# A change to a kernel

A Trainium2 kernel in Tile for eight cores. Each change is traced through the code before it is run; then its result is given, and at the end why.

## The inputs

From the reference program:

~~~python
D_MODEL = 1024
BATCH = 1
SEQ = 1024
DEPTH = 1
GRID_W = 64
CTX_LEN = 256
HEAD_DIM = 128
N_Q_HEADS = 8
N_KV_HEADS = 2
Q_PER_KV = N_Q_HEADS // N_KV_HEADS
Q_BLOCK = 128
ROPE_THETA = 10000.0
GLA_HEADS = 4
GLA_DK = D_MODEL // (2 * GLA_HEADS)
GLA_DV = D_MODEL // GLA_HEADS
GLA_GATE_RANK = 16
GLA_GATE_NORM = 16.0
GLA_CHUNK = 64
D_FF = 4 * D_MODEL
EPS = 1e-6
IN_SIZES = (
    N_KV_HEADS * HEAD_DIM,
    N_KV_HEADS * HEAD_DIM,
    GLA_HEADS * GLA_DK,
    GLA_HEADS * GLA_DV,
    GLA_GATE_RANK,
    GLA_GATE_RANK,
    N_Q_HEADS * HEAD_DIM,
    GLA_HEADS * GLA_DK,
    GLA_HEADS * GLA_DV,
    D_MODEL,
    D_MODEL,
)
N_CTX_GROUPS = 6
D_IN = int(sum(IN_SIZES))
IN_OFFSETS = tuple(int(o) for o in np.cumsum(IN_SIZES)[:-1])
CTX_COLS = int(sum(IN_SIZES[:N_CTX_GROUPS]))
kernel_name = 'hybrid_gqa_gla_dit_layer'
_drawn_inputs = setup_float32
def setup_float32(seed: int = 0) -> dict:
    key = jax.random.key(0)
    ks = jax.random.split(key, 24)
    f32 = jnp.float32
    def nrm(k, shape, scale=1.0):
        return jax.random.normal(k, shape, f32) * scale
    L, D = DEPTH, D_MODEL
    return {
        'x': nrm(ks[0], (BATCH, SEQ, D)),
        'c': nrm(ks[1], (BATCH, D)),
        'ctx': nrm(ks[2], (BATCH, CTX_LEN, D)),
        'c_ctx': nrm(ks[3], (D,)),
        'w_ada': nrm(ks[4], (L, D, 6 * D), 0.5 * D ** -0.5),
        'b_ada': nrm(ks[5], (L, 6 * D), 0.02),
        'norm1': 1.0 + nrm(ks[6], (L, D), 0.02),
        'w_in': nrm(ks[7], (L, D, D_IN), D ** -0.5),
        'q_norm': 1.0 + nrm(ks[8], (L, HEAD_DIM), 0.02),
        'k_norm': 1.0 + nrm(ks[9], (L, HEAD_DIM), 0.02),
        'w_gk_fwd': nrm(ks[10], (L, GLA_GATE_RANK, GLA_HEADS * GLA_DK), GLA_GATE_RANK ** -0.5),
        'b_gk_fwd': nrm(ks[11], (L, GLA_HEADS * GLA_DK), 0.1),
        'w_gk_bwd': nrm(ks[12], (L, GLA_GATE_RANK, GLA_HEADS * GLA_DK), GLA_GATE_RANK ** -0.5),
        'b_gk_bwd': nrm(ks[13], (L, GLA_HEADS * GLA_DK), 0.1),
        'gla_norm': 1.0 + nrm(ks[14], (L, GLA_DV), 0.02),
        'w_br_attn': nrm(ks[15], (L, N_Q_HEADS * HEAD_DIM, D), (N_Q_HEADS * HEAD_DIM) ** -0.5),
        'w_br_gla': nrm(ks[16], (L, GLA_HEADS * GLA_DV, D), (GLA_HEADS * GLA_DV) ** -0.5),
        'w_out': nrm(ks[17], (L, D, D), D ** -0.5),
        'norm2': 1.0 + nrm(ks[18], (L, D), 0.02),
        'w_mlp1': nrm(ks[19], (L, D, D_FF), D ** -0.5),
        'w_mlp2': nrm(ks[20], (L, D_FF, D), D_FF ** -0.5),
    }
def setup_float32(seed=0):
    import zlib
    import numpy as np
    out = dict(_drawn_inputs(seed))
    spreads = {}
    factors = {'ctx': 5.289,
     'c_ctx': 4.573,
     'norm1': 8.0,
     'q_norm': 32.884,
     'k_norm': 29.904,
     'w_gk_fwd': 3.789,
     'b_gk_fwd': 8.0,
     'w_gk_bwd': 4.127,
     'b_gk_bwd': 8.0,
     'gla_norm': 21.574,
     'norm2': 17.989}
    for name, (base, spread) in spreads.items():
        noise = np.random.default_rng([zlib.crc32(name.encode()), seed]).standard_normal(out[name].shape)
        drawn = base * np.exp(spread * noise) if base else spread * noise
        out[name] = jnp.asarray(drawn.astype(out[name].dtype))
    for name, factor in factors.items():
        out[name] = (out[name] * factor).astype(out[name].dtype)
    return out
def setup_inputs():
    return {k: jnp.asarray(v).astype(jnp.bfloat16) for k, v in setup_float32(0).items()}
~~~

## The kernel

This version passes the check below. Parts that the changes do not touch are left out, as marked.

~~~python
import numpy as np
import ml_dtypes
from concourse import mybir
import concourse.bass as bass
BF = mybir.dt.bfloat16
F32 = mybir.dt.float32
U8 = mybir.dt.uint8
AF = mybir.ActivationFunctionType
ALU = mybir.AluOpType
AX = mybir.AxisListType
ALL = ("core_a", "core_b", "hbm")
GROUPS = [list(range(8))]
EPS = 1e-6
MEM_LIMIT = 186 * 1024
def input_shard_spec():
    return {"x": (None, ALL, None), "ctx": (None, ALL, None)}
def gate_matrices():
    n = 128
    t = np.arange(n)
    m = np.zeros((5, n, n), np.float32)
    s = -1.0 / 16.0
# ... lines 22 to 37 left out
def diag_masks():
# ... lines 39 to 43 left out
    out = np.stack([np.tile(f, (1, 4)), np.tile(b, (1, 4))], axis=1)
# ... lines 45 to 52 left out
def kernel(tc, ins, outs):
    nc = tc.nc
    out = outs[0]
    pid = nc.sync.partition_id()
# ... lines 57 to 62 left out
    w_in = ins["w_in"][0]
    w_ada = ins["w_ada"][0]
    b_ada = ins["b_ada"][0]
    ctxs = []
    def pool(**kw):
        p = tc.tile_pool(**kw)
        ctxs.append(p)
        return p.__enter__()
    mem = pool(name="mem", bufs=1)
    wk = pool(name="wk", bufs=2)
    placed = []
    class Planner:
        def tile(self, shape, dtype, name, life=(0, 99)):
            n = 4 if dtype == F32 else (1 if dtype == U8 else 2)
            for d in shape[1:]:
                n *= d
            n = (n + 31) // 32 * 32
            busy = sorted((o, o + m) for o, m, a, b in placed if a <= life[1] and life[0] <= b)
            gaps, at = [], 0
            for lo, hi in busy + [(MEM_LIMIT, MEM_LIMIT)]:
                if at + n <= lo:
                    gaps.append((at, lo))
                at = max(at, hi)
            assert gaps, name
            off = gaps[-1][1] - n if life[1] - life[0] >= 4 else gaps[0][0]
            placed.append((off, n, life[0], life[1]))
            return mem.tile(shape, dtype, name=name, offset=off)
    sb = Planner()
    ps = pool(name="ps", bufs=3, space=bass.MemoryType.PSUM)
    turn = [0]
    def bank(dtype=F32, tag=None):
        if tag is None:
            tag = ("gla", "att", "gla", "att", "gla")[turn[0] % 5]
            turn[0] += 1
        return ps.tile([128, 512 if dtype == F32 else 1024], dtype, name="bank", tag=tag, bufs=3 if tag == "gla" else 2)
    def bank3():
        return ps.tile([128, 1536], F32, name="pS", tag="pS", bufs=1)
    dma = nc.sync.dma_start
    V, A, T, P = nc.vector, nc.scalar, nc.tensor, nc.gpsimd
    def kview(ap):
        return ap.rearrange("(k p) c -> p k c", p=128)
    def after(ld, deps):
        for g_ in deps:
            tc.add_manual_dep(ld.ins, g_.ins.name, mybir.DependencyInfo(mybir.DependencyClass.Sync, mybir.DependencyReason.DATA), reason="after the early exchanges")
    gh = pid // 2
    x_own = sb.tile([128, 1024], BF, name="x_own")
    dma(out=x_own[:], in_=ins["x"][0])
    rows = sb.tile([16, 128], BF, name="rows", life=(0, 0))
    A.dma_start(out=rows[0:8, :], in_=ins["c"][0].rearrange("(k p) -> k p", p=128))
    A.dma_start(out=rows[8:16, :], in_=ins["c_ctx"].rearrange("(k p) -> k p", p=128))
    ident = sb.tile([128, 128], BF, name="ident")
    P.dma_start(out=ident[:], in_=id_d[:])
    wad1 = sb.tile([128, 8, 256], BF, name="wad1", life=(0, 0))
    dma(out=wad1[:], in_=kview(w_ada[:, bass.ds(pid * 256, 256)]))
    rowsb = sb.tile([10, 128], BF, name="rowsb", life=(0, 0))
    dma(out=rowsb[0:2, :], in_=b_ada[bass.ds(pid * 256, 256)].rearrange("(b p) -> b p", p=128))
    dma(out=rowsb[2:10, :], in_=ins["norm1"][0].rearrange("(k p) -> k p", p=128))
    wlr = sb.tile([128, 8, 32], BF, name="wlr", life=(0, 1))
    with nc.allow_non_contiguous_dma(reason="small"):
        dma(out=wlr[:], in_=kview(w_in[:, 2048:2080]))
    wkv = sb.tile([128, 8, 512], BF, name="wkv", life=(0, 1))
    wkv_v = kview(w_in[:, 0:512])
    for i in range(2):
# ... lines 126 to 132 stand in the diff
        v = kview(src)
        step = kt // parts
        for q_ in range(parts):
            after(dma(out=t[:, q_ * step : (q_ + 1) * step, :], in_=v[:, q_ * step : (q_ + 1) * step, :]), gate_on)
        return t
    mh = sb.tile([128, 8], F32, name="mh")
    P.memset(mh[:], -0.5)
    ph_ = sb.tile([128, 8], F32, name="ph_")
    P.memset(ph_[:], 0.5)
    def rsqrt_(o, i, eps=EPS):
        p, n = o.shape[0], o.shape[1]
        P.tensor_scalar(out=o, in0=i, scalar1=eps, scalar2=None, op0=ALU.add)
        P.tensor_tensor(out=o, in0=o, in1=mh[0:p, 0:n], op=ALU.pow)
# ... lines 146 to 166 left out
    kvx = sb.tile([128, 8, 320], BF, name="kvx", life=(0, 5))
    hxf = [h[:].rearrange("p r k t -> p r (k t)") for h in hx]
    ex = Exchanges([mods[:], hxf[0], hxf[1], lr[:], kvx[:], hc[:]])
    junk = sb.tile([128, 1024], BF, name="junk", life=(0, 1))
    ssx = sb.tile([128, 2], F32, name="ssx", life=(0, 1))
    rx = sb.tile([128, 2], F32, name="rx", life=(0, 1))
    xn = sb.tile([128, 1024], BF, name="xn", life=(0, 0))
    cn = sb.tile([32, 1024], BF, name="cn", life=(0, 1))
    xT_own = sb.tile([128, 2, 4, 128], BF, name="xT_own", life=(0, 1))
# ... lines 176 to 182 stand in the diff
    ssk = sb.tile([128, 4], F32, name="ssk", life=(0, 1))
    wgk = sb.tile([128, 256], BF, name="wgk", life=(0, 1))
    P.memset(lr_own[:], 0.0)
    P.memset(lr_own[32:33, :], 1.0)
    P.memset(ssk[:], 1.0)
    P.memset(wgk[:], 0.0)
    early = tc.manual_schedule(engines={mybir.EngineType.PE, mybir.EngineType.DVE, mybir.EngineType.Activation, mybir.EngineType.Pool})
    early.__enter__()
    A.activation(out=junk[:], in_=x_own[:], func=AF.Square, scale=1.0 / 32.0, accum_out=ssx[:, 0:1])
    prw = bank(BF)
    T.transpose(prw[:, 0:16], rows[:], ident[0:16, 0:16])
    prb = bank(BF)
    T.transpose(prb[:, 0:10], rowsb[:], ident[0:10, 0:10])
    A.activation(out=th[:], in_=prw[:, 0:16], func=AF.Tanh, scale=0.5)
    rsqrt_(rx[:, 0:1], ssx[:, 0:1])
    V.scalar_tensor_tensor(out=s2[:].rearrange("p k s -> p s k"), in0=th[:].rearrange("p (s k) -> p s k", s=2), scalar=1.0,
                           in1=prw[:, 0:16].rearrange("p (s k) -> p s k", s=2), op0=ALU.add, op1=ALU.mult)
# ... lines 200 to 202 left out
    for b in range(2):
        for k in range(8):
            T.matmul(pm[:, b * 2 : b * 2 + 2], lhsT=wad1[:, k, b * 128 : (b + 1) * 128], rhs=s2[:, k, :], start=(k == 0), stop=(k == 7))
    for b in range(2):
        V.tensor_scalar(out=mod_own[:, b, :], in0=pm[:, 2 * b : 2 * b + 2], scalar1=0.5, scalar2=cols[:, b : b + 1], op0=ALU.mult, op1=ALU.add)
    ex.gather(mods[:], mod_own[:].rearrange("p a b -> p (a b)"))
    for g in range(2):
        px = bank(BF)
        for k in range(4):
            T.transpose(px[:, k * 128 : (k + 1) * 128], xn[:, (4 * g + k) * 128 : (4 * g + k + 1) * 128], ident[:])
        if g == 0:
            got_xT = [V.tensor_copy(xT_own[:, g].rearrange("p k t -> p (k t)"), px[:, 0:512])]
        else:
            A.copy(out=xT_own[:, g].rearrange("p k t -> p (k t)"), in_=px[:, 0:512])
        ex.gather(hxf[g], xT_own[:, g].rearrange("p k t -> p (k t)"))
    def load(out_, in_, deps=got_xT):
        after(dma(out=out_, in_=in_), deps)
    gqk = sb.tile([128, 2, 128], BF, name="gqk", life=(0, 1))
    load(gqk[:, 1, :], ins["k_norm"].broadcast_to([128, 128]))
    ropek = sb.tile([128, 2, 64], F32, name="ropek", life=(0, 1))
    load(ropek[:], rope_d[bass.ds(pid, 1)].rearrange("o p c d -> p (o c) d"))
    load(wgk[0:16, 0:128], ins["w_gk_fwd"][0][:, bass.ds(gh * 128, 128)])
    load(wgk[16:32, 128:256], ins["w_gk_bwd"][0][:, bass.ds(gh * 128, 128)])
    load(wgk[32:33, 0:128], ins["b_gk_fwd"][:, bass.ds(gh * 128, 128)])
    load(wgk[32:33, 128:256], ins["b_gk_bwd"][:, bass.ds(gh * 128, 128)])
    wC = sb.tile([128, 8, 384], BF, name="wC", life=(0, 2))
    for i, off in enumerate((512 + gh * 128, 1024 + pid * 128, 2080 + pid * 128)):
        load(wC[:, :, i * 128 : (i + 1) * 128], kview(w_in[:, bass.ds(off, 128)]))
    load(gqk[:, 0, :], ins["q_norm"].broadcast_to([128, 128]))
    gm = sb.tile([128, 2, 5, 128], BF, name="gm", life=(1, 1))
    load(gm[:], gm_d[:])
    ropeq = sb.tile([128, 2, 8, 64], F32, name="ropeq", life=(1, 1))
# ... lines 235 to 241 stand in the diff
    for i in range(2):
        V.scalar_tensor_tensor(out=sc[:, :, i], in0=mv[:, 1, :, i], scalar=1.0, in1=cols[:, 2:10], op0=ALU.add, op1=ALU.mult)
    def modulate(dst, src, a, b, E):
        if E is A:
            A.activation(out=dst, in_=src, func=AF.Identity, scale=a, bias=b)
        else:
            E.tensor_scalar(out=dst, in0=src, scalar1=a, scalar2=b, op0=ALU.mult, op1=ALU.add)
# ... lines 249 to 259 left out
    def gain_tables(E, tab, raw, n, g):
# ... lines 261 to 263 left out
        gneg = wk.tile([128, 2, 32], F32, name="gneg", bufs=1)
        E.tensor_scalar(out=gneg[:], in0=gv_[:, :, 1, :], scalar1=-1.0, scalar2=None, op0=ALU.mult)
        for h in range(2):
            E.tensor_tensor(out=tv[:, :, 0, :, h, :], in0=rv[:, :, 0], in1=gv_[:, :, h, :].unsqueeze(1).to_broadcast([128, n, 2, 32]), op=ALU.mult)
            E.tensor_tensor(out=tv[:, :, 1, :, h, :], in0=rv[:, :, 1], in1=(gneg[:] if h == 0 else gv_[:, :, 0, :]).unsqueeze(1).to_broadcast([128, n, 2, 32]), op=ALU.mult)
    def rope(src, tab):
        tv = tab[:, 1, :].rearrange("p (a h f) -> p a h f", a=2, h=2)
        sv = src.rearrange("p (a h f) -> p a h f", a=2, h=2)
        t1 = wk.tile([128, 128], F32, name="rope1", bufs=1)
        t2 = wk.tile([128, 128], F32, name="rope2", bufs=1)
        t2v = t2[:].rearrange("p (a h f) -> p a h f", a=2, h=2)
        V.tensor_tensor(out=t1[:], in0=src, in1=tab[:, 0, :], op=ALU.mult)
        for h in range(2):
            V.tensor_tensor(out=t2v[:, :, h, :], in0=sv[:, :, 1 - h, :], in1=tv[:, :, h, :], op=ALU.mult)
        return t1, t2
# ... lines 279 to 288 left out
    A.activation(out=junk[0:32, :], in_=c_own[:], func=AF.Square, scale=1.0 / 32.0, accum_out=ssx[0:32, 1:2])
# ... lines 290 to 292 left out
    for k in range(8):
        T.transpose(pc[:, k * 32 : (k + 1) * 32], cn[:, k * 128 : (k + 1) * 128], ident[0:32, 0:32])
    for h in range(2):
        A.activation(out=junk[:, 0:128], in_=pkv[:, h * 128 : (h + 1) * 128], func=AF.Square, scale=128.0**-0.5, accum_out=ssk[:, h : h + 1])
    rsqrt_(rk[:, 0:2], ssk[:, 0:2])
    A.copy(out=cT_own[:].rearrange("p k t -> p (k t)"), in_=pc[:, 0:256])
# ... lines 299 to 312 left out
    for h in range(2):
        A.copy(out=kvs[:, 4 * h : 4 * h + 4, 192:320], in_=pkv[:, 256 + h * 128 : 256 + (h + 1) * 128].unsqueeze(1).to_broadcast([128, 4, 128]))
    gain_tables(V, tabk[:], ropek[:].unsqueeze(1), 1, gqk[:, 1, :])
    modulate_x(2, V)
    modulate_x(3, A)
    for h in range(2):
        A.activation(out=junk[0:32, 0:128], in_=pkc[0:32, h * 128 : (h + 1) * 128], func=AF.Square, scale=128.0**-0.5, accum_out=ssk[0:32, 2 + h : 3 + h])
# ... lines 320 to 322 left out
    modulate_x(6, P)
    A.copy(out=kco[:, 2:4, :].rearrange("p h d -> p (h d)"), in_=pkc[0:32, 256:512])
    modulate_x(5, V)
    for h in range(2):
        t1, t2 = rope(pkv[:, h * 128 : (h + 1) * 128], tabk[:, 0])
        V.tensor_tensor(out=t1[:], in0=t1[:], in1=t2[:], op=ALU.add)
        V.tensor_scalar_mul(kro[:, h, :], t1[:], rk[:, h : h + 1])
        V.scalar_tensor_tensor(out=kco[:, h, :], in0=pkc[0:32, h * 128 : (h + 1) * 128], scalar=rk[0:32, 2 + h : 3 + h], in1=gqk[0:32, 1, :], op0=ALU.mult, op1=ALU.mult)
    sp = sb.tile([128, 10, 256], BF, name="sp", life=(1, 1))
    lrc = sb.tile([128, 8, 32], BF, name="lrc", life=(1, 1))
    A.copy(out=lrc[:], in_=lr[:, :, 128:160])
    lrcv = lrc[:].rearrange("p r t -> p (r t)")
    pgs = [(bank3(), range(6)), (bank(F32, "att"), range(6, 8)), (bank(F32, "att"), range(8, 10))]
    for pg, ts in pgs:
# ... lines 337 to 339 left out
    for pg, ts in pgs:
        A.activation(out=sp[:, ts[0] : ts[-1] + 1, :].rearrange("p t e -> p (t e)"), in_=pg[:, 0 : len(ts) * 256], func=AF.Softplus, scale=-1.0)
    ssq = sb.tile([128, 8], F32, name="ssq", life=(1, 1))
    qT = sb.tile([128, 8, 128], BF, name="qT", life=(1, 5))
    kT = sb.tile([128, 8, 128], BF, name="kT", life=(1, 4))
    gqT = sb.tile([128, 8, 128], BF, name="gqT", life=(1, 4))
    kvt = sb.tile([128, 10, 256], BF, name="kvt", life=(1, 4))
    ktok, vtok = kvt[:, :, 0:128], kvt[:, :, 128:256]
    rq = sb.tile([128, 8], F32, name="rq", life=(1, 5))
    nrq = sb.tile([128, 8], F32, name="nrq", life=(1, 5))
    etot = sb.tile([128, 2, 10], F32, name="etot", life=(1, 4))
    ek = sb.tile([128, 10, 2, 128], BF, name="ek", life=(1, 4))
# ... lines 352 to 355 left out
    kTc = sb.tile([128, 2, 8, 32], BF, name="kTc", life=(1, 5))
    sqj = sb.tile([128, 128], BF, name="sqj", life=(1, 2))
    def xmm(t):
        pp = bank(F32, "gla")
        for k in range(8):
            T.matmul(pp[:, 0:384], lhsT=hxt(t, k), rhs=wC[:, k, :], start=(k == 0), stop=(k == 7))
        return pp
    def total_decay():
        pe = bank(F32, "att")
        for d in range(2):
            last = 127 if d == 0 else 0
            for t in range(10):
                T.matmul(pe[:, d * 10 + t : d * 10 + t + 1], lhsT=sp[:, t, d * 128 : (d + 1) * 128], rhs=gm[:, d, 0, last : last + 1], start=True, stop=True)
        A.activation(out=etot[:].rearrange("p d t -> p (d t)"), in_=pe[:, 0:20], func=AF.Exp)
    def key_decay(t0, n):
        pk = bank3()
        for t in range(t0, t0 + n):
            for d in range(2):
                o = ((t - t0) * 2 + d) * 128
                T.matmul(pk[:, o : o + 128], lhsT=gm[:, d, 4, :], rhs=sp[:, t, d * 128 : (d + 1) * 128], start=True, stop=True)
        A.activation(out=ek[:, t0 : t0 + n].rearrange("p t d e -> p (t d e)"), in_=pk[:, 0 : n * 256], func=AF.Exp)
    pps = [xmm(0)]
    key_decay(0, 6)
    pkt = bank(BF, "gla")
    for h in range(2):
        o = h * 192
        T.transpose(pkt[:, o : o + 128], kro[:, h, :], ident[:])
        T.transpose(pkt[:, o + 128 : o + 160], kco[:, h, :], ident[0:32, 0:32])
        T.transpose(pkt[:, o + 160 : o + 192], kco[:, 2 + h, :], ident[0:32, 0:32])
    for h in range(2):
        got_kv = [V.tensor_copy(kvs[:, 4 * h : 4 * h + 4, 0:192], pkt[:, h * 192 : (h + 1) * 192].unsqueeze(1).to_broadcast([128, 4, 192]))]
    ex.scatter(kvx[:], kvs[:].rearrange("p s f -> p (s f)"))
# ... lines 388 to 390 left out
    for i, off in enumerate((3104 + gh * 128, 3616 + pid * 128)):
        load(wgq[:, :, i * 128 : (i + 1) * 128], kview(w_in[:, bass.ds(off, 128)]), got_kv)
    dmask = sb.tile([128, 2, 512], U8, name="dmask", life=(1, 4))
    load(dmask[:], dm_d[:], got_kv)
    def inner_decay(b):
# ... lines 396 to 400 left out
        A.activation(out=E[g][d][:, :, i : i + 2, :].rearrange("p a i t -> p i a t"), in_=pev, func=AF.Exp)
        A.activation(out=En[g][d][:, i : i + 2, :], in_=pev[:, :, 1, :], func=AF.Exp, scale=-1.0)
    def gla_query(n):
        pq = bank(F32, "gla")
        for k in range(8):
            T.matmul(pq[:], lhsT=wgq[:, k, 0:128], rhs=hxn(n, k), start=(k == 0), stop=(k == 7))
        V.tensor_scalar(out=gqT[:, 4 * n : 4 * n + 4, :].rearrange("p t d -> p (t d)"), in0=pq[:], scalar1=128.0**-0.5, scalar2=None, op0=ALU.mult)
    pqts, qros = [], []
    def turn_pair(p):
        if p % 2 == 0:
            pqts.append(bank(BF, "att"))
        pqt, qro = pqts[-1], qros[p]
        for j in range(2):
            i = 2 * (p % 2) + j
            T.transpose(pqt[:, i * 128 : (i + 1) * 128], qro[:, j, :], ident[:])
            T.transpose(pqt[:, (4 + i) * 128 : (5 + i) * 128], ktok[:, 2 * p + j, :], ident[:])
        if p % 2:
            g4 = slice(2 * p - 2, 2 * p + 2)
            A.copy(out=qT[:, g4, :].rearrange("p t d -> p (t d)"), in_=pqt[:, 0:512])
            V.tensor_copy(kT[:, g4, :].rearrange("p t d -> p (t d)"), pqt[:, 512:1024])
    def query_norm(n):
        g4 = slice(4 * n, 4 * n + 4)
        rsqrt_(rq[:, g4], ssq[:, g4])
        P.tensor_scalar(out=nrq[:, g4], in0=rq[:, g4], scalar1=-(128.0**-0.5), scalar2=None, op0=ALU.mult)
        P.tensor_scalar(out=rq[:, g4], in0=rq[:, g4], scalar1=128.0**-0.5, scalar2=None, op0=ALU.mult)
    def gated_levels(g, d):
        gs = slice(4 * g, 4 * g + 4)
        P.tensor_tensor(out=kLs[g][d][:], in0=E[g][d][:, 2:4], in1=kT[:, gs].unsqueeze(1).to_broadcast([128, 2, 4, 128]), op=ALU.mult)
    def gated_keys(g, d):
        en = En[g][d]
        V.scalar_tensor_tensor(out=en[:], in0=en[:], scalar=1e37, in1=kT[:, 4 * g : 4 * g + 4], op0=ALU.min, op1=ALU.mult)
    def gated_queries(g, d):
        gs = slice(4 * g, 4 * g + 4)
        e = E[g][d]
        V.scalar_tensor_tensor(out=e[:, 1], in0=e[:, 1], scalar=1e37, in1=gqT[:, gs], op0=ALU.min, op1=ALU.mult)
        V.tensor_tensor(out=e[:, 2:4], in0=e[:, 2:4], in1=gqT[:, gs].unsqueeze(1).to_broadcast([128, 2, 4, 128]), op=ALU.mult)
    def gated_carry(g, d):
        e = E[g][d]
        P.tensor_tensor(out=e[:, 0], in0=e[:, 0], in1=gqT[:, 4 * g : 4 * g + 4], op=ALU.mult)
    def decay_keys(t, E_):
        E_.tensor_tensor(out=ek[:, t], in0=ek[:, t], in1=ktok[:, t, :].unsqueeze(1).to_broadcast([128, 2, 128]), op=ALU.mult)
    ats = [sb.tile([128, 8, 128], BF, name=f"at{d}", life=(1, 4)) for d in range(2)]
    for at in ats:
        P.memset(at[:], 0.0)
# ... lines 445 to 467 stand in the diff
            t3 = wk.tile([128, 2, 128], F32, name="rope_t3", bufs=1)
            qro = wk.tile([128, 2, 128], BF, name="qro")
            v1_, v2_, v3_, vo_ = [x[:].rearrange("p t (a h f) -> p (t a) h f", a=2, h=2) for x in (t1, t2, t3, qro)]
            V.tensor_tensor(out=v2_, in0=v1_, in1=cs[0].unsqueeze(2).to_broadcast([128, 4, 2, 32]), op=ALU.mult)
            for h in range(2):
                V.tensor_tensor(out=v3_[:, :, h, :], in0=v1_[:, :, 1 - h, :], in1=cs[1], op=ALU.mult)
            for h in range(2):
                V.tensor_tensor(out=vo_[:, :, h, :], in0=v2_[:, :, h, :], in1=v3_[:, :, h, :], op=ALU.add if h else ALU.subtract)
            qros.append(qro)
        if t == 1:
            gate_on.append(V.tensor_copy(v1[:, 0:8, :], kvx[:, :, 192:320]))
            wad2 = sb.tile([128, 8, 512], BF, name="wad2", life=(1, 3))
            load(wad2[:, :, 0:256], kview(w_ada[:, bass.ds(3072 + pid * 256, 256)]), gate_on)
            load(wad2[:, :, 256:512], kview(w_ada[:, bass.ds(gto, 256)]), gate_on)
            bgt = sb.tile([128, 256], BF, name="bgt", life=(1, 3))
            load(bgt[:], ins["b_ada"][:, bass.ds(gto, 256)].to_broadcast([128, 256]), gate_on)
            V.tensor_copy(kTc[:], kvx[:, :, 128:192].rearrange("p r (c t) -> p c r t", c=2))
            for k in range(8):
                modulate(hcm[:, k], hc[:].rearrange("p r (k t) -> p r k t", k=8)[:, :, k, :], sc[:, k, 1:2], sh[:, k, 1:2], P)
        if t == 2:
            turn_pair(0)
            pvc = bank(BF, "att")
# ... lines 490 to 495 stand in the diff
            query_norm(0)
        if t == 4:
            turn_pair(1)
            gated_levels(0, 0)
            gated_keys(0, 0)
            gla_query(0)
# ... lines 502 to 508 stand in the diff
            decay_keys(4, P)
    query_norm(1)
# ... lines 511 to 550 stand in the diff
        pa = bank(BF, "att")
        T.transpose(pa[:, 0:128], held[i][:], ident[:])
        A.copy(out=aT[:, i * 128 : (i + 1) * 128], in_=pa[:, 0:128])
    oT = sb.tile([128, 1024], BF, name="oT", life=(2, 4))
    sbf = [sb.tile([128, 8, 128], BF, name=f"sbf{d}", life=(2, 4)) for d in range(2)]
    w_ga = stream("w_ga", w_in[:, 4640:5664], (2, 6))
    w_gg = stream("w_gg", w_in[:, 5664:6688], (2, 6))
    g_r = sb.tile([128, 8, 128], BF, name="g_r", life=(2, 7))
    o_r = sb.tile([128, 8, 128], BF, name="o_r", life=(2, 7))
# ... lines 560 to 562 left out
    gT = sb.tile([128, 1024], BF, name="gT", life=(2, 5))
    mod2 = sb.tile([128, 2], F32, name="mod2", life=(2, 5))
    sc2 = sb.tile([128, 8], F32, name="sc2", life=(2, 8))
    srep = sb.tile([128, 8, 128], BF, name="srep", life=(2, 3))
    gt_own = sb.tile([128, 256], F32, name="gt_own", life=(2, 5))
    tga = [sb.tile([128, 1024], BF, name=f"tga{i}", life=(4, 7)) for i in range(2)]
    m2v = mods2[:].rearrange("p (m r) b -> p m (r b)", m=2)
    ex = Exchanges([g_r[:], mods2[:], gts[:], o_r[:], a_r[:]])
    def ctx_kv(c):
# ... lines 572 to 588 stand in the diff
        pm2 = bank(F32, "gla")
# ... lines 590 to 633 stand in the diff
                A.copy(out=at[j0 : j0 + 64, gs, i0 : i0 + 64], in_=plv[j0 : j0 + 64, :, i0 : i0 + 64])
            else:
                for b in range(2):
                    j0, i0 = (64 * b, 64 * b + 32) if d == 0 else (64 * b + 32, 64 * b)
                    A.copy(out=at[j0 : j0 + 32, gs, i0 : i0 + 32], in_=plv[j0 : j0 + 32, :, i0 : i0 + 32])
    def gla_out(g):
        pO = bank(F32, "gla")
        for i in range(4):
            t = g * 4 + i
            o = pO[:, i * 128 : (i + 1) * 128]
# ... lines 644 to 649 stand in the diff
    def merge_gate(i, n):
# ... lines 651 to 684 stand in the diff
    slot(7, [(gla_out, 1)], [(merge_gate, 1, 0)])
    osq = sb.tile([128, 8, 128], BF, name="osq", life=(5, 7))
    og = sb.tile([128, 8, 128], BF, name="og", life=(5, 7))
    ones = sb.tile([128, 128], BF, name="ones", life=(5, 7))
    rt = sb.tile([128, 4], F32, name="rt", life=(5, 7))
# ... lines 690 to 696 stand in the diff
            for b in range(2):
# ... lines 698 to 703 stand in the diff
        for h in range(4):
            T.matmul(prr[:, h * 128 : (h + 1) * 128], lhsT=rep[:, h, :], rhs=ident[:], start=True, stop=True)
# ... lines 706 to 718 stand in the diff
    gt1 = gts[:, 0:4, :].rearrange("p r d -> p (r d)")
    gt2 = gts[:, 4:8, :].rearrange("p r d -> p (r d)")
    halves = [slice(0, 512), slice(512, 1024)]
    for n, sl in enumerate(halves):
        pyg = bank(F32, "gla")
        for r in range(8):
            T.matmul(pyg[:], lhsT=og[:, r, :], rhs=w_bg[:, r, sl], start=(r == 0), stop=(r == 7))
        V.scalar_tensor_tensor(out=y2[:, sl], in0=tga[1][:, sl], scalar=1.0, in1=pyg[:], op0=ALU.add, op1=ALU.mult)
    V.scalar_tensor_tensor(out=sc2[:], in0=m2v[:, 1, :], scalar=1.0, in1=coln[:, 2:10], op0=ALU.add, op1=ALU.mult)
    sh2b = sb.tile([128, 8, 128], BF, name="sh2b", life=(7, 8))
    V.tensor_copy(sh2b[:], m2v[:, 0, :].unsqueeze(2).to_broadcast([128, 8, 128]))
    for n, sl in enumerate(halves):
        pya = bank(F32, "gla")
        for r in range(8):
            T.matmul(pya[:], lhsT=a_r[:, r, :], rhs=w_ba[:, r, sl], start=(r == 0), stop=(r == 7))
        y1 = wk.tile([128, 512], F32, name="y1", tag="f2k", bufs=2)
        V.scalar_tensor_tensor(out=y1[:], in0=tga[0][:, sl], scalar=1.0, in1=pya[:], op0=ALU.add, op1=ALU.mult)
        V.tensor_tensor(out=y[:, sl], in0=y1[:], in1=y2[:, sl], op=ALU.add)
    shw = sb.tile([128, 512], BF, name="shw", life=(8, 9))
    for n in range(2):
        py = bank(BF, "gla")
        for k in range(4):
            T.transpose(py[:, k * 128 : (k + 1) * 128], y[:, (4 * n + k) * 128 : (4 * n + k + 1) * 128], ident[:])
        A.activation(out=yT[:, 4 * n : 4 * n + 4, :].rearrange("p k t -> p (k t)"), in_=py[:, 0:512], func=AF.Copy, scale=0.5)
    widths = (320, 320, 256, 128)
    starts = (0, 320, 640, 896)
    rcvs = [sb.tile([128, 8, w], BF, name=f"rcv{c}", life=(8, 11)) for c, w in enumerate(widths)]
    xalls = [sb.tile([128, 8, w], BF, name=f"xall{c}", life=(8, 11)) for c, w in enumerate(widths)]
# ... lines 747 to 757 left out
    def x1_part(n):
        sl = slice(n * 256, (n + 1) * 256)
        pw = bank(F32, "gla")
        for k in range(8):
            T.matmul(pw[:, 0:256], lhsT=yT[:, k, :], rhs=w_o[:, k, sl], start=(k == 0), stop=(k == 7))
        t = wk.tile([128, 256], F32, name="xr", tag="f2k", bufs=2)
        V.tensor_tensor(out=t[:], in0=pw[:, 0:256], in1=gt1[:, sl], op=ALU.mult)
        V.tensor_tensor(out=x1[:, sl], in0=t[:], in1=x_own[:, sl], op=ALU.add)
        A.copy(out=x1b[:, sl], in_=x1[:, sl])
        A.activation(out=sq2[:], in_=x1[:, sl], func=AF.Square, scale=1.0 / 32.0, accum_out=ss2[:, n : n + 1])
    def h2_part(n):
        ph = bank(BF, "att")
        for k in range(2):
            T.transpose(ph[:, k * 128 : (k + 1) * 128], x1b[:, (2 * n + k) * 128 : (2 * n + k + 1) * 128], ident[:])
        for j in range(2):
            k = 2 * n + j
            o_ = h2_own[:, n, j, :]
            if j:
                A.activation(out=o_, in_=ph[:, j * 128 : (j + 1) * 128], func=AF.Copy, scale=sc2[:, k : k + 1])
# ... lines 777 to 783 left out
    psh = bank(F32, "gla")
# ... lines 785 to 788 left out
    A.copy(out=shw[:], in_=psh[:])
    V.tensor_reduce(out=ss2[:, 4:5], in_=ss2[:, 0:4], axis=AX.X, op=ALU.add)
    V.tensor_scalar(out=ss2[:, 5:6], in0=ss2[:, 4:5], scalar1=EPS, scalar2=None, op0=ALU.add)
    P.tensor_tensor(out=ss2[:, 6:7], in0=ss2[:, 5:6], in1=ph_[:, 0:1], op=ALU.pow)
    V.tensor_scalar_mul(ir_own[:], ident[:], ss2[:, 6:7])
# ... lines 794 to 798 left out
    snds = [sb.tile([128, 8, w], BF, name=f"snd{c}", life=(10, 10)) for c, w in enumerate(widths)]
    xo = sb.tile([128, 1024], BF, name="xo", life=(10, 11))
    def hidden(a, ks):
        n, f = a // 4, a % 4
        for k in ks:
            T.matmul(acc[a], lhsT=w_1[:, k, f * 128 : (f + 1) * 128], rhs=h2[k // 2][:, 4 * n : 4 * n + 4, k % 2, :], start=(k == 0), stop=False)
        if ks[-1] == 7:
            T.matmul(acc[a], lhsT=shw[:, f * 128 : (f + 1) * 128], rhs=irs[:, 4 * n : 4 * n + 4, :], start=False, stop=True)
    def squared(a):
        n, f = a // 4, a % 4
        rl = wk.tile([128, 512], F32, name="rl", tag="f2k", bufs=2)
        A.activation(out=rl[:], in_=acc[a], func=AF.Relu)
# ... lines 811 to 822 stand in the diff
        pz = bank()
        for r in range(8):
            T.matmul(pz[:, 0:w], lhsT=ident[:], rhs=rcvs[c][:, r, :], start=(r == 0), stop=(r == 7))
        t = wk.tile([128, 320], F32, name="xz", tag="f2k", bufs=2)
        V.tensor_tensor(out=t[:, 0:w], in0=pz[:, 0:w], in1=gt2[:, sl], op=ALU.mult)
        V.tensor_tensor(out=xo[:, sl], in0=t[:, 0:w], in1=x1[:, sl], op=ALU.add)
        ex.gather(xalls[c][:], xo[:, sl])
        dma(out=outv[:, :, sl], in_=xalls[c][:])
    def mlp2(c, r):
        p2 = bank()
        w, o = widths[c], starts[c]
        s_ = snds[c][:, r, :]
        for f in range(4):
            T.matmul(p2[:, 0:w], lhsT=u[:, f, r * 128 : (r + 1) * 128], rhs=w_2[:, f, o : o + w], start=(f == 0), stop=(f == 3))
        if r % 2:
            A.activation(out=s_, in_=p2[:, 0:w], func=AF.Copy, scale=r2[:, r, :])
# ... lines 839 to 847 stand in the diff
    finish_piece(3)
    early.__exit__(None, None, None)
    ex.close()
    for p in reversed(ctxs):
        p.__exit__(None, None, None)
~~~

## The check

Each version is built for the chip and then run in the instruction-level simulator with its race detector on. The run must end, and the outputs must be finite and agree with the reference within bounds. A version can fail by a data race, a semaphore race, a deadlock, NaN or inf, wrong values, a read of memory that it has not written, or a refusal by the build. The simulator fills memory that was never written with NaN and refuses most reads of bytes that still belong to an earlier tile. Tile gives a tile its slot at its first write; tiles of one tag take their slots in the order in which the code first writes them, while other ready work may be reordered; a deadlock over slots is found when the kernel is built.

## Change 1, to the kernel above

~~~diff
--- before.py
+++ after.py
@@ -126,7 +126,7 @@
         dma(out=wkv[:, 4 * i : 4 * i + 4], in_=wkv_v[:, 4 * i : 4 * i + 4])
     c_own = sb.tile([32, 1024], BF, name="c_own", life=(0, 1))
     dma(out=c_own[:], in_=ins["ctx"][0])
-    rowsn = sb.tile([11, 128], BF, name="rowsn", life=(0, 1))
+    rowsn = sb.tile([12, 128], BF, name="rowsn", life=(0, 1))
     gate_on = []
     def stream(name, src, life, parts=4, cols=1024, kt=8):
         t = sb.tile([128, kt, cols], BF, name=name, life=life)
@@ -176,7 +176,7 @@
     cT_own = sb.tile([128, 8, 32], BF, name="cT_own", life=(0, 1))
     s2 = sb.tile([128, 8, 2], BF, name="s2", life=(0, 3))
     cols = sb.tile([128, 10], F32, name="cols")
-    coln = sb.tile([128, 11], F32, name="coln")
+    coln = sb.tile([128, 12], F32, name="coln")
     th = sb.tile([128, 16], F32, name="th", life=(0, 0))
     mod_own = sb.tile([128, 2, 2], F32, name="mod_own", life=(0, 1))
     lr_own = sb.tile([128, 160], BF, name="lr_own", life=(0, 1))
@@ -235,7 +235,7 @@
     load(ropeq[:], ropeq_d[:])
     load(rowsn[0:2, :], b_ada[bass.ds(3072 + pid * 256, 256)].rearrange("(b p) -> b p", p=128))
     load(rowsn[2:10, :], ins["norm2"][0].rearrange("(k p) -> k p", p=128))
-    load(rowsn[10:11, :], ins["gla_norm"][:, bass.ds((pid % 2) * 128, 128)])
+    load(rowsn[10:12, :], ins["gla_norm"][0].rearrange("(b p) -> b p", p=128))
     mv = mods[:].rearrange("p (m r) (b s) -> p m (r b) s", m=2, b=2)
     sh = mv[:, 0]
     sc = sb.tile([128, 8, 2], F32, name="sc", life=(0, 1))
@@ -445,23 +445,19 @@
     gto = 2048 + pid * 256 + (pid // 4) * 2048
     pps.append(xmm(1))
     prn_ = bank(BF, "att")
-    T.transpose(prn_[:, 0:11], rowsn[:], ident[0:11, 0:11])
-    V.tensor_copy(coln[:], prn_[:, 0:11])
-    gain = sb.tile([128, 1], F32, name="gain")
-    V.tensor_scalar(out=gain[:], in0=coln[:, 10:11], scalar1=0.5, scalar2=None, op0=ALU.mult)
-    key_decay(6, 4)
-    total_decay()
+    T.transpose(prn_[:, 0:12], rowsn[:], ident[0:12, 0:12])
+    V.tensor_copy(coln[:], prn_[:, 0:12])
     t1 = None
     for t in range(8):
         pp = pps[t]
+        A.copy(out=kvt[:, t, :], in_=pp[:, 0:256])
+        A.activation(out=sqj[:], in_=pp[:, 256:384], func=AF.Square, scale=128.0**-0.5, accum_out=ssq[:, t : t + 1])
+        if t % 2 == 0:
+            t1 = wk.tile([128, 2, 128], F32, name="rope_t1", bufs=1)
+        V.tensor_tensor(out=t1[:, t % 2, :], in0=pp[:, 256:384], in1=gqk[:, 0, :], op=ALU.mult)
         inner_decay(t)
         if t > 0 and t < 7:
             pps.append(xmm(t + 1))
-        A.copy(out=kvt[:, t, :], in_=pp[:, 0:256])
-        if t % 2 == 0:
-            t1 = wk.tile([128, 2, 128], F32, name="rope_t1", bufs=1)
-        V.tensor_tensor(out=t1[:, t % 2, :], in0=pp[:, 256:384], in1=gqk[:, 0, :], op=ALU.mult)
-        A.activation(out=sqj[:], in_=pp[:, 256:384], func=AF.Square, scale=128.0**-0.5, accum_out=ssq[:, t : t + 1])
         if t % 2:
             cs = [ropeq[:, i, t - 1 : t + 1, :].rearrange("p t (a f) -> p (t a) f", a=2) for i in range(2)]
             t2 = wk.tile([128, 2, 128], F32, name="rope_t2", bufs=1)
@@ -490,6 +486,9 @@
             for c in range(2):
                 T.transpose(pvc[:, c * 128 : (c + 1) * 128], kTc[:, 1, 4 * c : 4 * c + 4, :].rearrange("p r t -> p (r t)"), ident[:])
             V.tensor_copy(v1[:, 8:10, :], pvc[:, 0:256].rearrange("p (c d) -> p c d", c=2))
+        if t == 2:
+            key_decay(6, 4)
+            total_decay()
         if t == 3:
             for i in range(3):
                 decay_keys(i, P)
@@ -502,7 +501,6 @@
         if t == 5:
             gated_levels(0, 1)
             gated_keys(0, 1)
-            gated_queries(0, 0)
         if t == 6:
             turn_pair(2)
             decay_keys(3, P)
@@ -511,40 +509,41 @@
     aT = sb.tile([128, 1024], BF, name="aT", life=(2, 5))
     held = {}
     def scores(i):
-        q = qT[:, i, :]
         pS = bank3()
         for n in range(2):
-            T.matmul(pS[:, n * 512 : (n + 1) * 512], lhsT=q, rhs=kvx[:, 4 * n : 4 * n + 4, 0:128], start=True, stop=True)
-        T.matmul(pS[:, 1024:1280], lhsT=q, rhs=kTc[:, 0].rearrange("p r t -> p (r t)"), start=True, stop=True)
+            T.matmul(pS[:, n * 512 : (n + 1) * 512], lhsT=qT[:, i, :], rhs=kvx[:, 4 * n : 4 * n + 4, 0:128], start=True, stop=True)
+        T.matmul(pS[:, 1024:1280], lhsT=qT[:, i, :], rhs=kTc[:, 0].rearrange("p r t -> p (r t)"), start=True, stop=True)
+        held[i] = pS
+    def largest(i):
         nm = wk.tile([128, 2], F32, name="nm")
-        V.tensor_reduce(out=nm[:, 0:1], in_=pS[:, 0:1280], axis=AX.X, op=ALU.max)
+        V.tensor_reduce(out=nm[:, 0:1], in_=held[i][:, 0:1280], axis=AX.X, op=ALU.max)
         V.tensor_tensor(out=nm[:, 1:2], in0=nm[:, 0:1], in1=nrq[:, i : i + 1], op=ALU.mult)
-        held[i] = (pS, nm)
+        held[i] = (held[i], nm)
     def expo(i):
         pS, nm = held[i]
         pr = wk.tile([128, 1280], BF, name="pr")
-        rs = wk.tile([128, 2], F32, name="rs")
+        rs = wk.tile([128, 2], F32, name="rs", bufs=3)
         A.activation(out=pr[:], in_=pS[:, 0:1280], func=AF.Exp, scale=rq[:, i : i + 1], bias=nm[:, 1:2], accum_out=rs[:, 0:1])
         held[i] = (pr, rs)
     def probs(i):
         pr, rs = held[i]
         V.reciprocal(rs[:, 1:2], rs[:, 0:1])
         pT = wk.tile([128, 10, 128], BF, name="pT")
-        for n, (k0, k1) in enumerate(((0, 8), (8, 10))):
+        for k0, k1 in ((0, 8), (8, 10)):
             pt = bank(BF, "att")
             for k in range(k0, k1):
                 T.transpose(pt[:, (k - k0) * 128 : (k - k0 + 1) * 128], pr[:, k * 128 : (k + 1) * 128], ident[:])
-            if n == 0:
-                A.copy(out=pT[:, 0:8, :].rearrange("p k q -> p (k q)"), in_=pt[:])
-            else:
-                A.copy(out=pT[:, 8:10, :].rearrange("p k q -> p (k q)"), in_=pt[:, 0:256])
+            A.copy(out=pT[:, k0:k1, :].rearrange("p k q -> p (k q)"), in_=pt[:, 0 : (k1 - k0) * 128])
         held[i] = (pT, rs)
     def values(i):
         pT, rs = held[i]
         pv = bank(F32, "att")
         for k in range(10):
             T.matmul(pv[:, 0:128], lhsT=pT[:, k, :], rhs=v1[:, k, :], start=(k == 0), stop=(k == 9))
-        ao = wk.tile([128, 128], BF, name="ao", bufs=1)
+        held[i] = (pv, rs)
+    def normed(i):
+        pv, rs = held[i]
+        ao = wk.tile([128, 128], BF, name="ao")
         A.activation(out=ao[:], in_=pv[:, 0:128], func=AF.Copy, scale=rs[:, 1:2])
         held[i] = ao
     def turned(i):
@@ -572,17 +571,17 @@
         pcx = bank(F32, "gla")
         for k in range(8):
             T.matmul(pcx[:, 0:256], lhsT=hcv[:, k, c * 128 : (c + 1) * 128], rhs=wC[:, k, 0:256], start=(k == 0), stop=(k == 7))
+        yield
         A.copy(out=kvt[:, 8 + c, :], in_=pcx[:, 0:256])
         decay_keys(8 + c, V)
     def out_gate(n):
         pgo = bank(F32, "gla")
         for k in range(8):
             T.matmul(pgo[:], lhsT=wgq[:, k, 128:256], rhs=hxn(n, k), start=(k == 0), stop=(k == 7))
+        yield
         tg = wk.tile([128, 512], F32, name="tg", tag="f2k", bufs=2)
         A.activation(out=tg[:], in_=pgo[:], func=AF.Tanh, scale=0.5)
-        tg2 = wk.tile([128, 512], F32, name="tg2", tag="f2k", bufs=2)
-        V.scalar_tensor_tensor(out=tg2[:], in0=tg[:], scalar=1.0, in1=pgo[:], op0=ALU.add, op1=ALU.mult)
-        A.activation(out=gT[:, n * 512 : (n + 1) * 512], in_=tg2[:], func=AF.Copy, scale=gain[:])
+        V.scalar_tensor_tensor(out=gT[:, n * 512 : (n + 1) * 512], in0=tg[:], scalar=1.0, in1=pgo[:], op0=ALU.add, op1=ALU.mult)
         if n:
             ex.scatter(g_r[:], gT[:])
     def ada2():
@@ -590,44 +589,53 @@
         for b in range(2):
             for k in range(8):
                 T.matmul(pm2[:, b : b + 1], lhsT=wad2[:, k, b * 128 : (b + 1) * 128], rhs=s2[:, k, 0:1], start=(k == 0), stop=(k == 7))
+        yield
         for b in range(2):
             V.tensor_scalar(out=mod2[:, b : b + 1], in0=pm2[:, b : b + 1], scalar1=0.5, scalar2=coln[:, b : b + 1], op0=ALU.mult, op1=ALU.add)
         ex.gather(mods2[:], mod2[:])
-        P.tensor_copy(srep[:], s2[:, :, 0:1].to_broadcast([128, 8, 128]))
+    def ada2_rows():
         pgt = bank(F32, "gla")
         for k in range(8):
             T.matmul(pgt[:, 0:256], lhsT=srep[:, k, :], rhs=wad2[:, k, 256:512], start=(k == 0), stop=(k == 7))
+        yield
         V.scalar_tensor_tensor(out=gt_own[:], in0=pgt[:, 0:256], scalar=0.5, in1=bgt[:], op0=ALU.mult, op1=ALU.add)
         ex.gather(gts[:], gt_own[:])
     order = [[8, 9] + list(range(8)), [9, 8] + list(range(7, -1, -1))]
     prev = [None, None]
-    def states(g, d):
-        pu = bank(F32, "gla")
-        ts = order[d][4 * g : min(4 * g + 4, 9)]
-        for i, t in enumerate(ts):
-            T.matmul(pu[:, i * 128 : (i + 1) * 128], lhsT=ek[:, t, d, :], rhs=vtok[:, t, :], start=True, stop=True)
-        for i, t in enumerate(ts):
-            n = 4 * g + i
-            s_new = wk.tile([128, 128], F32, name=f"state{d}")
-            u_ = pu[:, i * 128 : (i + 1) * 128]
-            if prev[d] is None:
-                V.tensor_copy(s_new[:], u_)
-            else:
-                V.scalar_tensor_tensor(out=s_new[:], in0=prev[d][:], scalar=etot[:, d, t : t + 1], in1=u_, op0=ALU.mult, op1=ALU.add)
-            prev[d] = s_new
-            if n >= 1:
-                P.tensor_copy(sbf[d][:, order[d][n + 1], :], s_new[:])
+    def states(g):
+        pus = []
+        for d in range(2):
+            pu = bank(F32, "gla")
+            for i, t in enumerate(order[d][4 * g : min(4 * g + 4, 9)]):
+                T.matmul(pu[:, i * 128 : (i + 1) * 128], lhsT=ek[:, t, d, :], rhs=vtok[:, t, :], start=True, stop=True)
+            pus.append(pu)
+        yield
+        for i, n in enumerate(range(4 * g, min(4 * g + 4, 9))):
+            for d in range(2):
+                s_new = wk.tile([128, 128], F32, name=f"state{d}")
+                u_ = pus[d][:, i * 128 : (i + 1) * 128]
+                if n == 0:
+                    V.tensor_copy(s_new[:], u_)
+                else:
+                    V.scalar_tensor_tensor(out=s_new[:], in0=prev[d][:], scalar=etot[:, d, order[d][n] : order[d][n] + 1], in1=u_, op0=ALU.mult, op1=ALU.add)
+                prev[d] = s_new
+                if n >= 1:
+                    P.tensor_copy(sbf[d][:, order[d][n + 1], :], s_new[:])
     def within(g, d):
         gs = slice(4 * g, 4 * g + 4)
         e, en, at, kL = E[g][d], En[g][d], ats[d], kLs[g][d]
         pd = bank(F32, "gla")
         for i in range(4):
             T.matmul(pd[:, i * 128 : (i + 1) * 128], lhsT=en[:, i, :], rhs=e[:, 1, i, :], start=True, stop=True)
-        V.copy_predicated(at[:, gs, :].rearrange("p t e -> p (t e)"), dmask[:, d, :], pd[:])
+        pls = []
         for l in range(2):
             pl = bank(F32, "gla")
             for i in range(4):
                 T.matmul(pl[:, i * 128 : (i + 1) * 128], lhsT=kL[:, l, i, :], rhs=e[:, 2 + l, i, :], start=True, stop=True)
+            pls.append(pl)
+        yield
+        V.copy_predicated(at[:, gs, :].rearrange("p t e -> p (t e)"), dmask[:, d, :], pd[:])
+        for l, pl in enumerate(pls):
             plv = pl[:].rearrange("p (t e) -> p t e", t=4)
             if l == 0:
                 j0, i0 = (0, 64) if d == 0 else (64, 0)
@@ -644,6 +652,7 @@
             for d in range(2):
                 T.matmul(o, lhsT=sbf[d][:, t, :], rhs=E[g][d][:, 0, i, :], start=(d == 0), stop=False)
                 T.matmul(o, lhsT=vtok[:, t, :], rhs=ats[d][:, t, :], start=False, stop=(d == 1))
+        yield
         A.copy(out=oT[:, g * 512 : (g + 1) * 512], in_=pO[:])
         if g:
             ex.scatter(o_r[:], oT[:])
@@ -651,34 +660,51 @@
         pg = bank(F32, "gla")
         for k in range(8):
             T.matmul(pg[:], lhsT=hx_own[:, k, :], rhs=(w_ga, w_gg)[i][:, k, n * 512 : (n + 1) * 512], start=(k == 0), stop=(k == 7))
+        yield
         A.activation(out=tga[i][:, n * 512 : (n + 1) * 512], in_=pg[:], func=AF.Tanh, scale=0.5)
-    turn_pair(3)
-    gated_queries(0, 1)
-    scores(0)
-    expo(0)
-    gla_query(1)
+    def parts(fs):
+        gens = []
+        for f, *a in fs:
+            g_ = f(*a)
+            if g_ is not None:
+                next(g_)
+                gens.append(g_)
+        return gens
+    def end(gens):
+        for g_ in gens:
+            for _ in g_:
+                pass
+    def slot(i, one, two, last=()):
+        if i < 8:
+            scores(i)
+        if i > 1:
+            turned(i - 2)
+        if i > 0:
+            probs(i - 1)
+        if i < 8:
+            largest(i)
+            expo(i)
+        a = parts(one)
+        if i > 0:
+            values(i - 1)
+        end(a)
+        b = parts(two)
+        if i > 0:
+            normed(i - 1)
+        end(b)
+        end(parts(last))
+    P.tensor_copy(srep[:], s2[:, :, 0:1].to_broadcast([128, 8, 128]))
+    slot(0, [(turn_pair, 3)], [(gla_query, 1), (gated_queries, 0, 0), (ctx_kv, 0)])
     for t in (5, 6, 7):
         decay_keys(t, P)
-    def slot(i, one, two):
-        if i < 8:
-            scores(i)
-        probs(i - 1)
-        if i < 8:
-            expo(i)
-        for f, *a in one:
-            f(*a)
-        values(i - 1)
-        for f, *a in two:
-            f(*a)
-        turned(i - 1)
-    slot(1, [(ctx_kv, 0), (gated_keys, 1, 0)], [(ctx_kv, 1), (gated_levels, 1, 0), (gated_queries, 1, 0)])
-    slot(2, [(within, 0, 0), (gated_keys, 1, 1)], [(out_gate, 0), (gated_levels, 1, 1)])
-    slot(3, [(states, 0, 0), (states, 0, 1)], [(out_gate, 1)])
+    slot(1, [(ctx_kv, 1)], [(within, 0, 0), (gated_keys, 1, 0), (gated_levels, 1, 0), (gated_queries, 0, 1)])
+    slot(2, [(states, 0)], [(out_gate, 0), (gated_levels, 1, 1)])
+    slot(3, [(states, 1)], [(out_gate, 1), (gated_keys, 1, 1)])
     w_bg = stream("w_bg", ins["w_br_gla"][0], (3, 7))
-    slot(4, [(states, 1, 0), (states, 1, 1)], [(gated_carry, 0, 0), (gated_carry, 0, 1), (within, 0, 1)])
-    slot(5, [(states, 2, 0), (states, 2, 1), (ada2,)], [(gated_carry, 1, 0), (gated_carry, 1, 1), (within, 1, 0), (gated_queries, 1, 1)])
+    slot(4, [(states, 2), (within, 0, 1)], [(ada2,), (ada2_rows,), (gated_queries, 1, 0), (gated_carry, 0, 0), (gated_carry, 0, 1)])
     w_ba = stream("w_ba", ins["w_br_attn"][0], (4, 7))
-    slot(6, [(gla_out, 0)], [(within, 1, 1)])
+    slot(5, [(within, 1, 0), (gated_queries, 1, 1)], [(gla_out, 0), (gated_carry, 1, 0), (gated_carry, 1, 1), (merge_gate, 0, 0)])
+    slot(6, [(within, 1, 1)], [(merge_gate, 0, 1)])
     w_o = stream("w_o", ins["w_out"][0], (5, 8))
     w_1 = stream("w_1", ins["w_mlp1"][0][:, bass.ds(pid * 512, 512)], (5, 9), parts=2, cols=512)
     w_2 = stream("w_2", ins["w_mlp2"][0][bass.ds(pid * 512, 512), :], (5, 10), parts=2, kt=4)
@@ -690,7 +716,9 @@
     rep = sb.tile([128, 4, 128], BF, name="rep", life=(5, 7))
     def out_norm_1():
         A.activation(out=osq[:], in_=o_r[:], func=AF.Square)
-        V.tensor_tensor(out=og[:], in0=o_r[:], in1=g_r[:], op=ALU.mult)
+        for b in range(2):
+            ob, gb, rb = [x[:].rearrange("p (h b) t -> p b h t", b=2)[:, b] for x in (og, g_r, o_r)]
+            V.scalar_tensor_tensor(out=ob, in0=gb, scalar=coln[:, 10 + b : 11 + b], in1=rb, op0=ALU.mult, op1=ALU.mult)
     def out_norm_2():
         prn = bank(F32, "gla")
         for h in range(4):
@@ -698,6 +726,7 @@
                 T.matmul(prn[:, h : h + 1], lhsT=osq[:, 2 * h + b, :], rhs=ones[:, 0:1], start=(b == 0), stop=(b == 1))
         V.tensor_copy(rt[:], prn[:, 0:4])
         rsqrt_(rt[:], rt[:])
+        P.tensor_scalar(out=rt[:], in0=rt[:], scalar1=0.5, scalar2=None, op0=ALU.mult)
         V.tensor_copy(rep[:], rt[:].unsqueeze(2).to_broadcast([128, 4, 128]))
     def out_norm_3():
         prr = bank(F32, "gla")
@@ -706,13 +735,12 @@
         V.tensor_tensor(out=og[:].rearrange("p (h b) t -> p h b t", b=2), in0=og[:].rearrange("p (h b) t -> p h b t", b=2),
                         in1=prr[:].rearrange("p (h t) -> p h t", h=4).unsqueeze(2).to_broadcast([128, 4, 2, 128]), op=ALU.mult)
     P.memset(ones[:], 1.0 / 256.0)
-    slot(8, [(merge_gate, 1, 1), (out_norm_1,)], [])
+    slot(8, [(merge_gate, 1, 1)], [(out_norm_1,)])
+    turned(7)
     ex.scatter(a_r[:], aT[:])
     ex.close()
     out_norm_2()
-    merge_gate(0, 0)
     out_norm_3()
-    merge_gate(0, 1)
     y = sb.tile([128, 1024], BF, name="y", life=(7, 8))
     yT = sb.tile([128, 8, 128], BF, name="yT", life=(7, 8))
     y2 = sb.tile([128, 1024], F32, name="y2", life=(7, 7))
@@ -811,12 +839,15 @@
         V.scalar_tensor_tensor(out=u[:, f, n * 512 : (n + 1) * 512], in0=acc[a], scalar=0.0, in1=rl[:], op0=ALU.max, op1=ALU.mult)
     p3 = bank3()
     acc = [p3[:, i * 512 : (i + 1) * 512] for i in range(3)] + [bank(F32, t)[:] for t in ("gla", "gla", "gla", "att", "att")]
-    for q_ in range(4):
+    for q_ in range(3):
         for a in range(8):
             hidden(a, (2 * q_, 2 * q_ + 1))
-            if q_ == 3 and a >= 2:
-                for b in range(3) if a == 2 else (a,):
-                    squared(b)
+    for a in (4, 5, 6, 7, 3, 0, 1, 2):
+        hidden(a, (6, 7))
+        if a > 2:
+            squared(a)
+    for a in range(3):
+        squared(a)
     def finish_piece(c):
         w = widths[c]
         sl = slice(starts[c], starts[c] + w)
@@ -839,9 +870,9 @@
         else:
             V.tensor_scalar_mul(s_, p2[:, 0:w], r2[:, r, :])
     for c in range(4):
-        for r in range(8):
-            mlp2(c, r)
-            if c in (1, 2) and r == 4:
+        for j in range(8):
+            mlp2(c, (j + 4) % 8)
+            if c in (1, 2) and j == 6:
                 finish_piece(c - 1)
         ex.scatter(rcvs[c][:], snds[c][:].rearrange("p s f -> p (s f)"))
     finish_piece(2)
~~~

### Trace

1. The hunks in order.
 - `rowsn` and `coln` grow to 12, and `gla_norm` is loaded whole as rows 10:12.
 - `gain` goes. `key_decay(6, 4)` (tag `pS`) and `total_decay()` (tag `att`) move to t == 2. The copies out of `pps[t]` move ahead of `inner_decay`.
 - `gated_queries(0, 0)` leaves t == 5.
 - `scores` is split into `scores`/`largest`, and `values` into `values`/`normed`. `rs` gets 3 buffers and `ao` 2.
 - `ctx_kv`, `out_gate`, `ada2`, `ada2_rows`, `states`, `within`, `gla_out` and `merge_gate` become generators.
 - `slot` is rewritten with `parts`/`end`, with a new schedule; the `srep` copy moves up.
 - `out_norm_1` applies the gain; `out_norm_2` applies 0.5.
 - The last hidden quarter and the row order of `mlp2` change.

2. Do the gain bytes exist, and are they the right ones? `gla_norm[0]` has 256 values, so "(b p) -> b p" gives 2 rows for `rowsn[10:12]`. The transpose uses `ident[0:12, 0:12]`, and `prn_[:, 0:12]` fills `coln`. Hence `coln[p, 10+b]` is gla_norm[128b+p]. Before, each core took the half `pid % 2`, and block r of `g_r` comes from core r. The view "p (h b) t" puts b = r % 2, so block r meets half r % 2. The lost factor 0.5 returns as `P.tensor_scalar(out=rt[:] ... scalar1=0.5` after the power, on SBUF, which GpSimd may touch. `osq` still squares `o_r` without gain. The arithmetic is unchanged.

3. Does the moved `total_decay` starve tag `att` (2 slots)? At t == 2 `pqts[0]` is held until `turn_pair(1)` at t == 4, and `pvc` takes the other slot. `V.tensor_copy(v1[:, 8:10, :]...` reads `pvc` before `pe` is written, so `pe` takes the freed slot. Slots come from a free pool, so no wait on `pqts[0]` arises. `ek[6:10]` is written at t == 2; its first multiplication is `decay_keys(5..7)` or `ctx_kv(0)`, in or after slot 0. `etot` is first used in `states(0)`, slot 2. `inner_decay`'s bank is left out. Closed on the printed lines.

4. Do the attention handles line up? Slot 0: `scores(0)` stores pS, `largest(0)` makes (pS, nm), `expo(0)` makes (pr, rs). Slot 1: `probs(0)`, `values(0)`, then `normed(0)` gives `ao`. Slot 2: `turned(0)` reads it. Slot 8 runs `turned(6)`, `probs(7)`, `values(7)`, `normed(7)`; then the explicit `turned(7)` precedes `ex.scatter(a_r[:]`. `rs(i)` outlives `expo(i+1)`, two live of three. `pS` for i+1 follows `expo(i)`, in the previous slot. `pv` holds one `att` slot from `values` to `normed`; no function in `two` takes `att` from slot 1 on.

5. Does each gated product see its operand in the proper state? `gated_levels` must read `e[2:4]` before `gated_queries` overwrites it. Levels come at t4, t5, slot 1, slot 2 for (0,0), (0,1), (1,0), (1,1); queries at slots 0, 1, 4, 5. `within` runs at slots 1, 4, 5, 6, and keys at t4, t5, slot 1, slot 3, always earlier. Carries at slots 4 and 5 precede `gla_out(0)` (after its own carries, slot 5) and `gla_out(1)` (slot 7). Group 1 of `kT` comes from `turn_pair(3)` and of `gqT` from `gla_query(1)`, both slot 0.

6. Do the generators overrun tag `gla` (3 slots)? `within` alone holds pd, pl, pl: exactly 3 in slots 1, 5 and 6. Slot 4 is `[(states, 2), (within, 0, 1)]`: two `pu` banks, pd, then two `pl` with none free. Can this lock? The Tensor queue stops at the first `pl` matmul until a `pu` is released. Its readers are the Vector ops of `states(2)`, where range(8, 9) gives one op per direction. They need `pu` (already written), `etot`, `prev` and a `state{d}` slot freed by the Pool copies of earlier states. None needs a Tensor instruction after `pl`. On the Vector queue, `largest(4)` and `gated_*` before them need only `scores(4)` and earlier work. Tensor stalls, Vector frees, Tensor resumes: no cycle, although the release comes later in the text than the waiting write.

7. Do moved uses violate planned lifetimes? `wad2`, `bgt` and `srep` end at 3 but are read in slot 4. The next streams are `w_bg` with life (3, 7), disjoint from them by plan, and `w_ba` (4, 7), now placed after slot 4, when all their readers stand before it. The `srep` copy now runs before slot 0; of the earlier tiles it may share only with those ending at or before 1, whose printed uses (`sp`, `gm`, `ropeq`, `ssq`) are past. The life of `hcm` is left out. `tga[0]` is first written in slot 5, and its possible earlier sharers end by 3. `w_ga` is streamed before slot 0.

8. Space in `wk`: growth is 32 bytes for `rs` and 256 for `ao`. Printed tiles, in bytes: gneg 256, rope1/2 1024, nm 64, rs 96, pr 5120, pT 5120, ao 512, f2k 4096, states 2048, rope_t1..t3 3072, qro 1024: 22432. With MEM_LIMIT 190464 the sum is 212896, against 212992 for the roughly 208 KiB that the Trainium skill's SBUF page gives. That leaves 96 bytes, if nothing is hidden in left-out lines. It fits on the printed lines; this is a thin margin. `coln` stays at 64 bytes after rounding, and `gain` disappears.

9. The MLP end. `range(3)` covers k 0..5; then k 6, 7 and the `shw` matmul with stop=True run for every a. `squared` runs once for each of 0..7. `mlp2` with r = 4 needs `u` of a = 4..7, and r = 0 needs a = 0..3; all are emitted earlier. `finish_piece(0)` and `(1)` come at j == 6, `(2)` and `(3)` after. The first `p2` banks wait for `squared` readers, and later ones for the readers of earlier `p2` and `pz` banks.

10. Exchanges keep the order g_r (slot 3), mods2, gts (slot 4), o_r (slot 7), a_r. `out_norm_1` makes ScalarE wait for `o_r` before `normed(7)`, but every core sends `o_r` in slot 7, so no core waits on a later send. New operands: `scalar_tensor_tensor` forms have at most one PSUM input, and Pool touches only SBUF.

11. Weighing: no certain fault follows. The riskiest new access is the `pl` write in slot 4, closed by the Vector reads in `states`, which depend on nothing behind it. The narrow `wk` room is the remaining doubt, ahead of unseen bank use. The forecast is that the version passes.

Verdict before the run: it passes the check (chance of passing: 75 in 100).

### Result

The version was refused by the build.

~~~text
 bytes=5120 bufs=1 align_bytes=32: bufs=1, kb=5.0
INFO     concourse:_compat.py:1108   offset=49536 bytes=5120 bufs=1 align_bytes=32: bufs=1, kb=5.0
INFO     concourse:_compat.py:1108   offset=41280 bytes=5120 bufs=1 align_bytes=32: bufs=1, kb=5.0
INFO     concourse:_compat.py:1108   offset=56704 bytes=5120 bufs=1 align_bytes=32: bufs=1, kb=5.0
INFO     concourse:_compat.py:1108   offset=49568 bytes=6144 bufs=1 align_bytes=32: bufs=1, kb=6.0
INFO     concourse:_compat.py:1108   offset=5120 bytes=8192 bufs=1 align_bytes=32: bufs=1, kb=8.0
INFO     concourse:_compat.py:1108   offset=19840 bytes=8192 bufs=1 align_bytes=32: bufs=1, kb=8.0
INFO     concourse:_compat.py:1108   offset=28032 bytes=8192 bufs=1 align_bytes=32: bufs=1, kb=8.0
INFO     concourse:_compat.py:1108   offset=126464 bytes=8192 bufs=1 align_bytes=32: bufs=1, kb=8.0
INFO     concourse:_compat.py:1108 wk: 21.90625 kb per partition, bufs=2 self.space=<MemoryType.SB: 'SB'>
INFO     concourse:_compat.py:1108   nm: bufs=2, kb=0.03125
INFO     concourse:_compat.py:1108   rs: bufs=3, kb=0.03125
INFO     concourse:_compat.py:1108   gneg: bufs=1, kb=0.25
INFO     concourse:_compat.py:1108   ao: bufs=2, kb=0.25
INFO     concourse:_compat.py:1108   rope1: bufs=1, kb=0.5
INFO     concourse:_compat.py:1108   rope2: bufs=1, kb=0.5
INFO     concourse:_compat.py:1108   qro: bufs=2, kb=0.5
INFO     concourse:_compat.py:1108   state0: bufs=2, kb=0.5
INFO     concourse:_compat.py:1108   state1: bufs=2, kb=0.5
INFO     concourse:_compat.py:1108   rope_t1: bufs=1, kb=1.0
INFO     concourse:_compat.py:1108   rope_t2: bufs=1, kb=1.0
INFO     concourse:_compat.py:1108   rope_t3: bufs=1, kb=1.0
INFO     concourse:_compat.py:1108   f2k: bufs=2, kb=2.0
INFO     concourse:_compat.py:1108   pr: bufs=2, kb=2.5
INFO     concourse:_compat.py:1108   pT: bufs=2, kb=2.5
=========================== short test summary info ============================
FAILED test.py::test_kernel
[cut]
~~~

## Trying a fix

Step 8 found this room and called it thin. The message gives `wk: 21.90625 kb`, its 22432 bytes; with MEM_LIMIT that is 212896, right at the roughly 208 KiB of step 8. The printed tail is cut before any refusal text, so an unseen reservation is likely. `rs` with `bufs: 3` and `ao` with `bufs: 2` added 288; a repair must return them, since fewer buffers suffice.

~~~diff
--- before.py
+++ after.py
@@ -523,5 +523,5 @@
         pS, nm = held[i]
         pr = wk.tile([128, 1280], BF, name="pr")
-        rs = wk.tile([128, 2], F32, name="rs", bufs=3)
+        rs = wk.tile([128, 2], F32, name="rs")
         A.activation(out=pr[:], in_=pS[:, 0:1280], func=AF.Exp, scale=rq[:, i : i + 1], bias=nm[:, 1:2], accum_out=rs[:, 0:1])
         held[i] = (pr, rs)
@@ -544,5 +544,5 @@
     def normed(i):
         pv, rs = held[i]
-        ao = wk.tile([128, 128], BF, name="ao")
+        ao = wk.tile([128, 128], BF, name="ao", bufs=1)
         A.activation(out=ao[:], in_=pv[:, 0:128], func=AF.Copy, scale=rs[:, 1:2])
         held[i] = ao
~~~

`wk` returns to 22144 bytes, the size of the passing kernel, and `mem` stays bounded by MEM_LIMIT. `turned(i - 2)` reads `ao` before `normed(i - 1)` writes the next, so one buffer is enough. `normed(i - 2)` ends `rs` one slot before `expo(i)`, so two are enough. The main risk is a second fault that the refusal hid, in the three `gla` banks of slot 4 or in left-out lines. Chance of passing: 77 in 100.

The patched version passed the check.

The run confirms that taking 288 bytes off `wk` lets the version build and pass, with the two buffer counts undone together and neither tested alone; it was not run on a chip. The patch cures the fault. It gives up the spare `rs` and `ao` buffers, so `normed` must wait for the transpose of the previous `ao`. "a repair must return them" is too strong: a lower `MEM_LIMIT` also shrinks the sum. The unseen reservation stays an inference.

## Why change 1 failed

The rule that decides is that `mem` and `wk` must fit together. In the code the planner puts `x_own` against the top, so `mem` ends at 190464 whatever else is freed. The refusal's own text is not printed; the listing of the pools, and a patch that alters nothing but two buffer counts in `wk`, show that the room was at fault. Before the change the sum was 212608, which built; with the change it was 212896. The real room for the two pools therefore lies from 212608 up to below 212896, and the smaller buffer counts had kept these lines inside it.

On a chip. The build refuses this version, so no program exists and nothing reaches a chip.

The trace in hindsight. Step 8 went wrong. Its total was right. The error was "It fits on the printed lines; this is a thin margin": it treated a figure of roughly 208 KiB as an exact 212992 and accepted 96 bytes of slack.

The printed code offered a firmer yardstick, the same sum for the kernel that passed. The change spent 288 bytes beyond the only total known to build. Even against 212992 that earlier total left only 384 bytes.

Step 8's "and `gain` disappears", like its remark on `coln`, is true but concerns `mem` tiles, which cannot lower the sum while the planner's top stays fixed. Step 4 had already counted "two live of three" for `rs`, so the third buffer could have been questioned there. Step 11 named the narrow room as the remaining doubt but still forecast a pass. The patched version passed with the schedule of slots and generators unchanged.

To carry over. When a change adds buffers to a pool that sits beside a region fixed by a hand-set ceiling, compare the new byte total with the total of the version that built, and do not close a margin of about a hundred bytes against an approximate capacity.
